# A change to a kernel

A Trainium2 kernel in raw Bass. Each change is traced through the code before it is run; then its result is given, and at the end why.

## The inputs

From the reference program:

~~~python
D_MODEL = 1024
BATCH = 1
SEQ = 512
DEPTH = 1
MIX_WIDTH = D_MODEL
HEAD_DIM = 64
ATT_WIDTH = MIX_WIDTH // 2
ATT_HEADS = ATT_WIDTH // HEAD_DIM
IDX_HEADS = 4
IDX_DIM = HEAD_DIM
TOPK_MAX = 256
Q_BLOCK = 128
ROPE_THETA = 10000.0
INDEXER_SCALE = (IDX_HEADS ** -0.5) * (IDX_DIM ** -0.5)
SSD_WIDTH = MIX_WIDTH - ATT_WIDTH
SSD_HEAD_DIM = 64
SSD_HEADS = SSD_WIDTH // SSD_HEAD_DIM
SSD_GROUPS = 2
D_STATE = 64
CONV_WIDTH = 4
CONV_CH = SSD_WIDTH + 2 * SSD_GROUPS * D_STATE
CHUNK = 128
N_GROUPS_MOE = 4
EXPERTS_PER_GROUP = 4
N_EXPERTS = N_GROUPS_MOE * EXPERTS_PER_GROUP
TOP_K_IN_GROUP = 2
EXPERT_FF = 256
ALPHA = (2 * DEPTH) ** 0.25
BETA = (8 * DEPTH) ** -0.25
LN_EPS = 1e-5
IN_SPLIT_SIZES = (ATT_WIDTH, HEAD_DIM, HEAD_DIM, IDX_HEADS * IDX_DIM, IDX_DIM, IDX_HEADS, SSD_WIDTH, CONV_CH, SSD_HEADS)
IN_WIDTH = sum(IN_SPLIT_SIZES)
IN_SPLIT_POINTS = tuple(int(v) for v in np.cumsum(IN_SPLIT_SIZES)[:-1])
DEPTH_2 = 2
MEM_LEN = 256
RNN_WIDTH = D_MODEL
def setup_inputs(seed=0):
    out = dict(first_inputs(seed))
    for name, value in second_inputs(seed + 1).items():
        if name != "x":
            out[name + "_2"] = value
    return out
def setup_inputs(seed=0):
    import zlib
    import numpy as np
    out = dict(_drawn_inputs(seed))
    spreads = {}
    factors = {'conv_b': 5.777,
     'b_route_group': 18.599,
     'b_route_expert': 8.0,
     'conv_b_2': 6.6,
     'b_rg_2': 200.0,
     'b_ig_2': 64.0,
     'sinks_2': 24.508}
    for name, (base, spread) in spreads.items():
        noise = np.random.default_rng([zlib.crc32(name.encode()), seed]).standard_normal(out[name].shape)
        drawn = base * np.exp(spread * noise) if base else spread * noise
        out[name] = jnp.asarray(drawn.astype(out[name].dtype))
    for name, factor in factors.items():
        out[name] = (out[name] * factor).astype(out[name].dtype)
    return out
~~~

## The kernel

This version passes the check below. Parts that the changes do not touch are left out, as marked.

~~~python
from contextlib import ExitStack
import numpy as np
import concourse.bass as bass
from concourse import mybir
ALU = mybir.AluOpType
ACT = mybir.ActivationFunctionType
F32 = mybir.dt.float32
F32R = mybir.dt.float32r
I32 = mybir.dt.int32
AX = mybir.AxisListType
P = 128
T = 512
NT = T // P
D = 1024
KD = D // P
# ... lines 16 to 21 left out
EXPERTS, GROUPS, FF1 = 16, 4, 256
# ... lines 23 to 27 left out
Q_HEADS2, KV_HEADS2, X_HEADS = 16, 2, 4
FF2 = 2816
# ... lines 30 to 36 stand in the diff
SLABS = L_BASE + LAYERS * N_LAYER
PER_GROUP = EXPERTS // GROUPS
SPILL = 3
BLOCKS = GROUPS + SPILL
# ... lines 41 to 48 stand in the diff
PHASE_SEMS = (
    "params_landed",
# ... lines 51 to 71 left out
    "chunk_products", "state_ready",
    "gate_in", "gate_exp",
# ... lines 74 to 80 stand in the diff
    "r_done", "i_done", "i_used", "tanh_done", "decay_done", "mult2", "mult", "gelu_done",
)
def tables():
# ... lines 84 to 102 left out
    c["cmask"] = np.where(j <= i, 0.0, NEG).astype(np.float32)
    c["cmask_t"] = np.where(j >= i, 0.0, NEG).astype(np.float32)
# ... lines 105 to 110 stand in the diff
    c["cos1"] = np.cos(ang1).T[np.arange(P) % 32].astype(np.float32)
    c["sin1"] = np.sin(ang1).T[np.arange(P) % 32].astype(np.float32)
# ... lines 113 to 117 left out
    return np.ascontiguousarray(np.concatenate([c[n] for n, _ in CONSTS], axis=1))
def build(nc, A, out):
    KB = 1024
    top = [(nc.sbuf_base + 63) // 64 * 64]
    def place(name, shape, dtype=F32, offset=None):
        size = 4 * int(np.prod(shape[1:]))
        if offset is None:
            offset, top[0] = top[0], (top[0] + size + 63) // 64 * 64
# ... lines 126 to 135 stand in the diff
    const = place("const", [P, NCONST])
    gain = place("gain", [P, 2, D])
    gain_f = place("gain_f", [P, 2, KD])
# ... lines 139 to 146 left out
    rdev = place("rdev", [P, NT])
    shift = place("shift", [P, NT])
# ... lines 149 to 155 stand in the diff
    short = place("short", [P, 1])
    sp = place("sp", [P, 8, 32])
# ... lines 158 to 164 left out
    route_b = place("route_b", [P, 20])
    rt = place("rt", [P, NT, 64])
    slots = place("slots", [P, 8])
    slot_no = nc.alloc_sbuf_tensor_at("slot_no", [P, NT], I32, offset=top[0])
    spill_no = nc.alloc_sbuf_tensor_at("spill_no", [P, SPILL], I32, offset=top[0] + 32)
    top[0] += 64
    spill = place("spill", [P, 8, 4])
    arena = top[0]
    consts = {}
    at = 0
    for name, width in CONSTS:
        consts[name] = const[:, at:at + width]
        at += width
    ident = consts["ident"]
    ps = nc.alloc_psum_tensor("ps", [P, 8, 512], F32)
# ... lines 180 to 192 left out
    narrow_f = place("narrow_f", [20, T], F32, 64)
# ... lines 194 to 200 left out
    xsk = place("xsk", [P, NT, 512], F32, 16)
    sq = place("sq", [P, 512], F32, 24)
# ... lines 203 to 224 stand in the diff
    kr = place("kr", [P, T], F32, 16)
    ks = place("ks", [P, 4, T], F32, 40)
# ... lines 227 to 271 left out
    with ExitStack() as ctx:
        def sem(name):
            return ctx.enter_context(nc.semaphore(name))
        s = {name: sem(name) for name in PHASE_SEMS}
# ... lines 276 to 278 left out
        raw_landed = [sem(f"raw_landed{i}") for i in range(RING)]
        hi_done, lo_done, slab_used = sem("hi_done"), sem("lo_done"), sem("slab_used")
        arrived, stored, start, loads_begun = sem("arrived"), sem("stored"), sem("start"), sem("loads_begun")
        first_landed, x_landed = sem("first_landed"), [sem("x_landed0"), sem("x_landed1")]
# ... lines 283 to 289 stand in the diff
            def __init__(self):
                self.n, self.base, self.turns, self.looped = 0, 0, 0, False
# ... lines 292 to 297 left out
        def view(w):
            return w.rearrange("(k p) n -> p k n", p=P)
# ... lines 300 to 306 stand in the diff
            w = view(A["w_in"][0])
            for c0, n in ((Q0, 256), (Q0 + 256, 256), (KV0, 256), (IQ0 + 128, 196)):
                yield from f_pair(w, c0, n)
            for c0 in (XBC0, XBC0 + 256, XBC0 + 512):
                yield from f_pair(w, c0)
# ... lines 312 to 319 stand in the diff
            w = view(A["w_in_2"][l])
            for c0 in [KK0, *range(QQ0, KK0, 256)]:
# ... lines 322 to 336 left out
            for p in range(2):
                yield from f_pair(branch, 256 * p)
# ... lines 339 to 357 stand in the diff
            def load(src):
                slot = slab.n % RING
                if slab.looped or slab.n >= RING:
                    sync.wait_ge(lo_done, slab.at(1 - RING))
                    if slab.looped:
                        sync.sem_inc(loads_begun, 1)
                k, n = src.shape[1], src.shape[2]
                sync.dma_start(w_raw[:, slot, :k * n].rearrange("p (k n) -> p k n", k=k), src)\
                    .then_inc(raw_landed[slot], 16)
                slab.n += 1
            for src in slabs_first():
# ... lines 369 to 380 stand in the diff
                w = A[name][0]
                return w[PER_GROUP * b + j] if b < GROUPS else w[bass.ds(spilled[b - GROUPS] * PER_GROUP + j, 1)][0]
            def load_up(u, half):
                ks_ = slice(4 * half, 4 * half + 4)
# ... lines 385 to 388 left out
                load_pair(pair_of(u, 2), w[:, 0:1, :], w[:, 1:2, :])
            def load_block(b):
# ... lines 391 to 419 stand in the diff
            def low(slot, value):
                pool.wait_ge(hi_done, value)
                pool.tensor_tensor(w_lo[:, slot, :], w_raw[:, slot, :], w_hi[:, slot, :].bitcast(F32),
                                   ALU.subtract).then_inc(lo_done, 1)
# ... lines 424 to 426 left out
                    .then_inc(cleared, 16)
            for n in range(N_FIRST):
# ... lines 429 to 435 stand in the diff
                pool.indirect_dma_start(ysum[:, t, :], None, ys, bass.IndirectOffsetOnAxis(slot_no[:, t:t + 1], 0))\
                    .then_inc(gathered, 16)
# ... lines 438 to 442 left out
        def _(pe):
            slab, phase = Count(), Count()
            used_later = [False]
            def mm(o, a, b, first=True, last=True, inc=None):
                ins = pe.matmul(o, a, b, start=first, stop=last)
                if inc is not None:
                    assert not used_later[0]
                    ins.then_inc(s[inc], 1)
                elif used_later[0]:
                    ins.then_inc(slab_used, 1)
                    used_later[0] = False
                return ins
            def flip(o, a, inc=None):
                n = a.shape[0]
                ins = pe.transpose(o, a, ident[:n, :n])
                if inc is not None:
                    assert not used_later[0]
                    ins.then_inc(s[inc], 1)
                elif used_later[0]:
                    ins.then_inc(slab_used, 1)
                    used_later[0] = False
            def flush():
                if used_later[0]:
                    pe.drain().then_inc(slab_used, 1)
                    used_later[0] = False
# ... lines 468 to 481 left out
            def three_t(o, xh, xl, wh, wl, first, last, inc=None):
                mm(o, xh, wh, first, False)
                mm(o, xh, wl, False, False)
                return mm(o, xl, wh, False, last, inc)
# ... lines 486 to 525 left out
            def narrow(bank, width, follow=False):
                slot = take()
                for k in range(KD):
                    col = k * width
                    if follow:
                        pe.wait_ge(s["lo_ready"], k + 1)
                    three(ps[:, bank, :], w_hi[:, slot, col:col + P], w_lo[:, slot, col:col + P], x_hi[:, k, :],
                          x_lo[:, k, :], k == 0, k == KD - 1, "narrow_products" if k == KD - 1 else None)
                used_later[0] = True
            def narrow_to_tokens(bank, width):
                pe.wait_ge(s["narrow_copied"], 1)
                for t in range(NT):
                    flip(ps[:, bank, t * 32:t * 32 + width], narrow_f[0:width, t * P:t * P + P],
                         "narrow_products" if t == NT - 1 else None)
# ... lines 540 to 675 left out
            to_features(ot1)
# ... lines 677 to 697 stand in the diff
                    pe.wait_ge(s["block_lo"], b + 1)
# ... lines 699 to 710 stand in the diff
                else:
# ... lines 712 to 718 left out
            def down(u):
# ... lines 720 to 723 left out
                pe.wait_ge(s["pair_lo"], n + 1)
                for k in range(2):
                    fk = slice(k * P, k * P + P)
# ... lines 727 to 741 stand in the diff
                    gate_and_up(step, 1)
                    if step % PER_GROUP == 2 and step // PER_GROUP + 1 < BLOCKS:
# ... lines 744 to 749 left out
            with pe.Fori(0, LAYERS) as l:
# ... lines 751 to 760 left out
                def turn(source, evacuated):
                    bank = small_bank()
                    pe.wait_ge(s["evacuated"], evacuated)
# ... lines 764 to 768 left out
                pe.wait_ge(s["evacuated"], 2)
# ... lines 770 to 915 left out
        def _(act):
            slab, phase = Count(), Count()
            links = [0]
            def link(ins):
                links[0] += 1
                ins.then_inc(s["act_link"], 1)
                act.wait_ge(s["act_link"], links[0])
            def barrier():
                act.drain().then_inc(arrived, 1)
                act.wait_ge(go[phase.n % 2], 1)
                act.drain()
                phase.n += 1
                links[0] = 0
            def split(count):
                for _ in range(count):
                    n = slab.n
                    act.wait_ge(raw_landed[n % RING], slab.turns * 16 + 16 * (n // RING + 1))
                    if slab.looped or n >= RING:
                        act.wait_ge(slab_used, slab.at(1 - RING))
                    act.activation(w_hi[:, n % RING, :], w_raw[:, n % RING, :], ACT.Copy).then_inc(hi_done, 1)
                    slab.n += 1
            def load(*pairs):
                for dst, src in pairs:
                    act.dma_start(dst, src).then_inc(s["params_landed"], 16)
            def high_parts(hi, nt=T, affine=None, base=0):
                for k in range(KD):
                    act.wait_ge(s["transposed"], base + k + 1)
                    if affine is None:
# ... lines 944 to 953 stand in the diff
                    act.wait_ge(s["maxima"], u + 1)
                    if u >= 4:
                        act.wait_ge(s["values_read"], u - 3)
                    for h in range(2):
                        act.activation(sc[:, u % 2, h, 0:w], sc[:, u % 2, h, 0:w], ACT.Exp,
                                       bias=nmax[:, u % 4, h:h + 1], accum_out=den[:, u % 4, h:h + 1])\
                           .then_inc(s["probs"], 1)
                exps(0)
                for u, unit in enumerate(units):
# ... lines 963 to 972 left out
                    else:
                        act.wait_ge(s["probs_t"], u + 1)
                        src = ps[:, 4 + u % 2, :].rearrange("p (h n) -> p h n", h=2)
                        act.activation(pt[:, u % 2, :, 0:w], src[:, :, 0:w], ACT.Copy)\
                           .then_inc(s["probs_t_copied"], 1)
            def softplus(e, x, log, u):
                act.wait_ge(s["sp_in"], 1)
                act.activation(e, x, ACT.Exp, scale=-1.0).then_inc(s["sp_exp"], 1)
# ... lines 981 to 987 left out
            def normalise_tiles():
                def normalise(t):
                    act.wait_ge(s["shift_ready"], t + 1)
                    act.activation(res[:, t, :], res[:, t, :], ACT.Identity, scale=rdev[:, t:t + 1],
                                   bias=shift[:, t:t + 1]).then_inc(s["normalised"], 1)
# ... lines 993 to 997 left out
            def norm_high_parts(base=0):
                high_parts(x_hi, affine=lambda k: (gain_f[:, 0, k:k + 1], gain_f[:, 1, k:k + 1]), base=base)
# ... lines 1000 to 1051 left out
            act.wait_ge(s["params_landed"], 16 * 6)
            split(1)
            barrier()
            for c in range(6):
                act.activation(xc1[:, c, :], pf[:, 8 + c, :], ACT.Identity, scale=taps[:, 3, c:c + 1],
                               bias=tap_bias[:, c:c + 1]).then_inc(s["taps0"], 1)
            act.activation(head_in[:, 3, :], head_in[:, 1, :], ACT.Exp).then_inc(s["gate_exp"], 1)
# ... lines 1059 to 1062 left out
            for c in range(4):
                act.wait_ge(s["transposed"], c + 1)
                act.activation(xt1[:, :, c * P:c * P + P], ps[:, c, :].rearrange("p (t n) -> p t n", t=NT),
                               ACT.Copy).then_inc(s["tokens_x"], 1)
# ... lines 1067 to 1069 left out
            act.activation(dec[:, 4, :], dec[:, 0, :], ACT.Exp).then_inc(s["decays"], 1)
            act.activation(dec[:, 5, :], dec[:, 3, :], ACT.Exp).then_inc(s["decays"], 1)
            act.activation(dec_t[:, :], dec[:, 2, :], ACT.Exp).then_inc(s["decays"], 1)
# ... lines 1073 to 1081 left out
            barrier()
            high_parts(oh1, affine=lambda k: (1.0, 0.0) if k < 4 else (norm_w[:, k - 4:k - 3], 0.0))
# ... lines 1084 to 1108 stand in the diff
                    act.wait_ge(s["both_full"], PER_GROUP * (b - 1))
                act.activation(xb_h[:, b % 2, :].rearrange("p (a n) -> p a n", a=2), ps[:, 5:7, :], ACT.Copy)\
                   .then_inc(s["block_hi"], 1)
            def block_store(b):
                act.wait_ge(s["down_done"], PER_GROUP * (b + 1))
                if b:
                    act.wait_ge(block_stored, 16 * b)
                act.activation(yb[:, :].rearrange("p (a n) -> p a n", a=2), ps[:, 2:4, :], ACT.Copy)\
# ... lines 1117 to 1126 stand in the diff
                if u >= 2:
                    act.wait_ge(s["hidden_unit"], u - 1)
                act.activation(esg[:, u % 2, :], ps[:, u % 2, 0:256], ACT.Silu).then_inc(s["silu_unit"], 1)
# ... lines 1130 to 1137 left out
                act.activation(eh[:, u % 2, :], ps[:, 4, 0:256], ACT.Copy).then_inc(s["hidden_h"], 1)
                if step + 1 < UNITS:
                    pair_high(pair_of(step + 1, 0))
                    pair_high(pair_of(step + 1, 1))
# ... lines 1142 to 1148 stand in the diff
                slab.enter(l * N_LAYER, l * (N_LAYER // RING))
                end = slab.n + N_LAYER
# ... lines 1151 to 1158 left out
                act.wait_ge(s["params_landed"], 16 * 6)
                softplus(lam[:, 2, :], lam[:, 1, :], lam[:, 4, :], lam[:, 3, :])
                for j in range(10):
                    act.wait_ge(s["products"], NT + j + 1)
                    dst = qf[:, j - 2, :] if j >= 2 else (kr[:, :] if j == 0 else vr[:, :])
                    act.activation(dst, ps[:, (j % 6), :], ACT.Copy).then_inc(s["evacuated"], 1)
                    if j % 2:
                        split(2)
                for x in range(len(UNITS2) + 4):
                    if x < len(UNITS2):
                        w = width2(UNITS2[x])
                        act.wait_ge(s["maxima"], x + 1)
                        for h in range(2):
                            act.activation(sc2[:, x % 4, h, 0:w + 1], sc2[:, x % 4, h, 0:w + 1], ACT.Exp,
                                           bias=nmax[:, x % 4, h:h + 1], accum_out=den[:, x % 4, h:h + 1])\
                               .then_inc(s["probs"], 1)
                    u = x - 1
                    if 0 <= u < len(UNITS2):
                        w = width2(UNITS2[u])
                        act.wait_ge(s["sums_inverted"], u + 1)
                        act.activation(sc2[:, u % 4, 1, 0:w], sc2[:, u % 4, 1, 0:w], ACT.Copy,
                                       scale=rden[:, u % 4, 1:2]).then_inc(s["divided_too"], 1)
                    u = x - 2
                    if 0 <= u < len(UNITS2):
# ... lines 1183 to 1186 left out
                        src = ps[:, 4 + u % 2, :].rearrange("p (h n) -> p h n", h=2)
# ... lines 1188 to 1321 left out
                act.wait_ge(s["params_landed"], 16 * 8)
# ... lines 1323 to 1327 left out
        def _(dve):
            phase = Count()
            links = [0]
            def link(ins):
                links[0] += 1
                ins.then_inc(s["dve_link"], 1)
                dve.wait_ge(s["dve_link"], links[0])
            def barrier():
                dve.wait_ge(arrived, 2)
                dve.drain()
# ... lines 1338 to 1340 left out
                dve.drain().then_inc(go[phase.n % 2], 1)
                phase.n += 1
                links[0] = 0
            def low_parts(hi, lo, source, nt=T, base=0):
                for k in range(KD):
                    dve.wait_ge(s["hi_ready"], base + k + 1)
                    dve.tensor_tensor(lo[:, k, 0:nt], source(k), hi[:, k, 0:nt].bitcast(F32), ALU.subtract)\
# ... lines 1348 to 1355 stand in the diff
                return v.unsqueeze(2).broadcast_to([v.shape[0], v.shape[1], n])
            def attention(units, width, sc, mask_of, scale, out_of, by_head=False):
                def front(u):
# ... lines 1359 to 1363 left out
                    dst, src = sc[:, u % 2, :, 0:w], ps[:, 2 * (u % 2):2 * (u % 2) + 2, 0:w]
                    mask = mask_of(unit)
                    if mask is None:
                        dve.tensor_scalar(dst, src, scale, None, ALU.mult).then_inc(s["scores_read"], 1)
# ... lines 1368 to 1371 left out
                    dve.tensor_reduce(high, dst, AX.X, ALU.max, negate=True).then_inc(s["maxima"], 1)
# ... lines 1373 to 1473 left out
                link(dve.tensor_tensor(ix[:, i - 1, w - P:w], ix[:, i - 1, w - P:w], consts["cmask"], ALU.add))
            link(dve.tensor_copy(mb[:, 0, 0:P], consts["cmask"]))
# ... lines 1476 to 1535 left out
            for c in range(NT):
# ... lines 1537 to 1551 left out
                for g in range(S_GROUPS):
                    ins = dve.tensor_tensor(heads(yt[:, 256 * g:256 * g + 256], 4), heads(ps[:, 5 + 2 * g, 0:256], 4),
# ... lines 1554 to 1564 left out
            dve.wait_ge(s["deviation"], 1)
            link(dve.reciprocal(rdev[:, :], dev[:, :]))
# ... lines 1567 to 1585 stand in the diff
                link(dve.tensor_reduce(best, logits, AX.X, ALU.max))
                link(dve.tensor_tensor(onehot, logits, one4(best, 4), ALU.is_equal))
# ... lines 1588 to 1595 left out
            dve.tensor_tensor(g_exp, g_log, one4(g_max, 4), ALU.subtract).then_inc(s["gate_in"], 1)
# ... lines 1597 to 1601 left out
            dve.tensor_tensor(total, before[:, NT - 1, :], g_hot[:, NT - 1, :], ALU.add).then_inc(s["group_hot"], 1)
            dve.wait_ge(s["counted"], 1)
            upto, of_group, spare = spill[:, 0, :], spill[:, 1, :], spill[:, 2, :]
            place_no, tmp4 = slots[:, 0:4], rt[:, :, 40:44]
# ... lines 1606 to 1620 left out
            link(dve.tensor_tensor(slots[:, 4:8], slots[:, 4:8], over, ALU.mult))
            link(dve.tensor_tensor(place_no, place_no, slots[:, 4:8], ALU.add))
# ... lines 1623 to 1633 stand in the diff
                link(dve.tensor_tensor(e_tmp, rt[:, :, 4 + 4 * g:8 + 4 * g], one4(rt[:, :, 28 + g:29 + g], 4), ALU.mult))
                link(dve.tensor_tensor(e_log, e_log, e_tmp, ALU.add))
            m1, m2, hot1, hot2, e12 = rt[:, :, 21:22], rt[:, :, 22:23], rt[:, :, 40:44], rt[:, :, 44:48], rt[:, :, 52:53]
            first_of_best(e_log, m1, hot1)
            link(dve.tensor_scalar(e_tmp, hot1, NEG, None, ALU.mult))
# ... lines 1639 to 1644 stand in the diff
            link(dve.tensor_scalar(w1, e12, 1.0, None, ALU.add))
            link(dve.tensor_tensor(w1, w1, gsum, ALU.mult))
            link(dve.reciprocal(w1, w1))
# ... lines 1648 to 1670 stand in the diff
                dve.wait_ge(s["silu_unit"], u + 1)
# ... lines 1672 to 1679 left out
                dve.tensor_tensor(el[:, u % 2, :], ps[:, 4, 0:256], eh[:, u % 2, :].bitcast(F32), ALU.subtract)\
                   .then_inc(s["hidden_l"], 1)
# ... lines 1682 to 1687 stand in the diff
                dve.scalar_tensor_tensor(res[:, t, :], res[:, t, :], ALPHA1, ysum[:, t, :], ALU.mult, ALU.add)\
                   .then_inc(s["summed"], 1)
# ... lines 1690 to 1696 stand in the diff
                softplus_end(lam[:, 0, :], lam[:, 2, :], lam[:, 3, :], lam[:, 4, :], lam[:, 5, :], lam[:, 6, :])
# ... lines 1698 to 1700 left out
                def turn(n, raw, dst):
# ... lines 1702 to 1706 left out
                    dve.tensor_tensor(dst, vbuf[:, 0, :], vbuf[:, 1, :], ALU.add).then_inc(s["turned"], 1)
# ... lines 1708 to 1770 left out
                for j in range(8):
                    dve.wait_ge(s["taps0"], j + 1)
                    for back in (1, 2, 3):
                        ins = dve.scalar_tensor_tensor(xc2[:, j, back:T], t4[:, j % 4, 0:T - back],
# ... lines 1775 to 1791 left out
                def low(j):
                    dve.wait_ge(s["hi_ready"], 8 + j + 1)
# ... lines 1794 to 1805 left out
                for p in range(4):
                    b = 4 * (p % 2)
                    for c in range(2):
                        j = 2 * p + c
                        dve.wait_ge(s["evacuated"], j + 1)
# ... lines 1811 to 1814 left out
                        dve.tensor_tensor(mg[:, j, :], mg[:, j, :], vbuf[:, c, :], ALU.add).then_inc(s["chunk_ready"], 1)
                    for j in (2 * p, 2 * p + 1):
                        dve.wait_ge(s["hi_ready"], j + 1)
# ... lines 1818 to 1824 stand in the diff
                attention(UNITS3, width3, sc3, lambda unit: None, 256 ** -0.5,
# ... lines 1826 to 1832 stand in the diff
                    for p in range(n // 2):
# ... lines 1834 to 1858 left out
            dve.wait_ge(s["normalised"], NT)
            residual_gain()
            dve.drain().then_inc(finished, 1)
# ... lines 1862 to 1887 left out
~~~

## The check

Each version is built for the chip and then run in the instruction-level simulator with its race detector on. The run must end, and the outputs must be finite and agree with the reference within bounds. A version can fail by a data race, a semaphore race, a deadlock, NaN or inf, wrong values, a read of memory that it has not written, or a refusal by the build. The simulator fills memory that was never written with NaN and refuses most reads of bytes that still belong to an earlier tile.

## Change 1, to the kernel above

~~~diff
--- before.py
+++ after.py
@@ -30,7 +30,7 @@
 XR0, GR0, QQ0, KK0, VV0, GRNN0, GATT0 = 0, 1024, 2048, 3072, 3200, 3328, 4352
 SLAB, RING = 1024, 3
 TAIL = 2
-N_FIRST = 28
+N_FIRST = 27
 N_LAYER = 168
 FF_HALVES = ((0, 12), (12, 10))
 L_BASE = N_FIRST
@@ -41,8 +41,9 @@
 UNITS = BLOCKS * PER_GROUP
 ROW = D + PER_GROUP
 PAIR = 2 * SLAB
+RAWS, SPLITS = 6, 4
 CONSTS = [("ident", 128), ("rot1", 128), ("dup", 128), ("duprot", 128), ("rot2", 128), ("swap", 128),
-          ("tri", 128), ("cmask", 128), ("cmask_t", 128), ("swamask", 256), ("one", 128),
+          ("tri", 128), ("cmask", 128), ("cmask_t", 128), ("swamask", 256), ("one", 128), ("count", 128),
           ("cos1", T), ("sin1", T), ("cos2", T), ("sin2", T)]
 NCONST = sum(n for _, n in CONSTS)
 LAYER_BARRIERS = 6
@@ -74,7 +75,7 @@
     "gates_full", "ups_full",
     "silu_done", "hidden", "hidden_hi", "hidden_lo",
     "first_half_summed",
-    "group_hot", "counted", "slots_ready",
+    "group_hot", "counted", "chosen", "slots_ready", "first_gates", "first_gates_copied",
     "pair_hi", "pair_lo", "pair_used",
     "both_full", "silu_unit", "hidden_unit", "hidden_turned", "hidden_h", "hidden_l", "down_done",
     "block_turned", "block_hi", "block_lo", "block_out",
@@ -105,6 +106,7 @@
     w = np.arange(2 * P)[None, :]
     c["swamask"] = np.where((w > i) & (w <= i + P), 0.0, NEG).astype(np.float32)
     c["one"] = np.ones((P, P), np.float32)
+    c["count"] = np.broadcast_to(j, (P, P)).astype(np.float32)
     pos = np.arange(T, dtype=np.float32)
     inv1 = np.float32(10000.0) ** (-np.arange(0, HD, 2, dtype=np.float32) / np.float32(HD))
     ang1 = (pos[:, None] * inv1[None, :]).astype(np.float32)
@@ -126,10 +128,12 @@
         else:
             offset = arena + int(offset * KB)
         return nc.alloc_sbuf_tensor_at(name, shape, dtype, offset=offset)
+    ring_at = top[0]
     w_raw = place("w_raw", [P, RING, SLAB])
     w_hi = place("w_hi", [P, RING, SLAB], F32R)
     w_lo = place("w_lo", [P, RING, SLAB], F32R)
-    res = place("res", [P, NT, D])
+    rows = place("rows", [P, NT, ROW])
+    res = rows[:, :, 0:D]
     x_at = top[0]
     x_hi = place("x_hi", [P, KD, T], F32R)
     x_lo = place("x_lo", [P, KD, T], F32R)
@@ -149,7 +153,6 @@
     nmax = place("nmax", [P, 4, 2])
     den = place("den", [P, 4, 2])
     rden = place("rden", [P, 4, 2])
-    vbuf_at = top[0]
     vbuf = place("vbuf", [P, 2, T])
     iw = place("iw", [P, NT, I_HEADS])
     top8 = place("top8", [P, 8])
@@ -203,22 +206,23 @@
     xdec = place("xdec", [P, NT, 512], F32, 38)
     oh1 = place("oh1", [P, KD, T], F32R, 0)
     ol1 = place("ol1", [P, KD, T], F32R, 16)
-    pair_raw = place("pair_raw", [P, RING, PAIR], F32, 0)
-    pair_h = place("pair_h", [P, RING, PAIR], F32R, 24)
-    pair_l = place("pair_l", [P, RING, PAIR], F32R, 48)
-    xblk = place("xblk", [P, 2, ROW], F32, 72)
-    esg = place("esg", [P, 2, 256], F32, 80.5)
-    ehd = place("ehd", [P, 2, 256], F32, 82.5)
-    eh = place("eh", [P, 2, 256], F32R, 84.5)
-    el = place("el", [P, 2, 256], F32R, 86.5)
-    yb = place("yb", [P, D], F32, 88.5)
-    early = x_at - arena
-    xrow = place("xrow", [P, NT, ROW], F32, early / KB)
-    ysum = place("ysum", [P, NT, D], F32, early / KB)
-    xb_h = place("xb_h", [P, 2, D], F32R, early / KB + 16.125)
-    xb_l0 = place("xb_l0", [P, D], F32R, early / KB + 24.125)
-    xb_l1 = place("xb_l1", [P, D], F32R, (vbuf_at - arena) / KB)
-    xb_l = (xb_l0, xb_l1)
+    below = (ring_at - arena) / KB
+    pair_raw = [place(f"pair_raw{i}", [P, PAIR], F32, 8 * i if i < 2 else below + 8 * (i - 2)) for i in range(RAWS)]
+    pair_h = place("pair_h", [P, SPLITS, PAIR], F32R, 16)
+    pair_l = place("pair_l", [P, SPLITS, PAIR], F32R, 48)
+    yb = place("yb", [P, D], F32, 80)
+    sel = place("sel", [P, NT, P], F32, 84)
+    route_w = place("route_w", [P, KD, 20], F32, 86)
+    early = (x_at - arena) / KB
+    xt = place("xt", [P, KD, T], F32, early)
+    xblk = place("xblk", [P, 2, ROW], F32, early)
+    esg = place("esg", [P, 2, 256], F32, early + 8.0625)
+    ehd = place("ehd", [P, 2, 256], F32, early + 10.0625)
+    eh = place("eh", [P, 2, 256], F32R, early + 12.0625)
+    el = place("el", [P, 2, 256], F32R, early + 14.0625)
+    ysum = place("ysum", [P, NT, D], F32, early)
+    xb_h = place("xb_h", [P, 2, D], F32R, early + 16.125)
+    xb_l = place("xb_l", [P, 2, D], F32R, early + 24.125)
     xs = nc.dram_tensor("xs", (BLOCKS * P, ROW), F32, kind="Internal").ap()
     ys = nc.dram_tensor("ys", (BLOCKS * P, D), F32, kind="Internal").ap()
     qf = place("qf", [P, 8, T], F32, 0)
@@ -283,7 +287,8 @@
         go = [sem("go_even"), sem("go_odd")]
         finished = sem("finished")
         blanked, cleared, scattered, block_stored, gathered = sem("blanked"), sem("cleared"), sem("scattered"), sem("block_stored"), sem("gathered")
-        pair_landed = [sem(f"pair_landed{i}") for i in range(RING)]
+        pair_landed = [sem(f"pair_landed{i}") for i in range(RAWS)]
+        pairs_read = sem("pairs_read")
         block_landed = [sem("block_landed0"), sem("block_landed1")]
         block = ctx.enter_context(nc.Block())
         class Count:
@@ -300,7 +305,7 @@
         def f_pair(v, c0, width=256):
             for h in range(2):
                 yield v[:, 4 * h:4 * h + 4, c0:c0 + width]
-        def rows(v, ks_, c0=0):
+        def rows_of(v, ks_, c0=0):
             for k in ks_:
                 yield v[:, k:k + 1, c0:c0 + D]
         def slabs_first():
@@ -312,8 +317,7 @@
             yield w[:, :, DT0:DT0 + 8]
             for h in range(4):
                 yield w[:, 2 * h:2 * h + 2, Z0:Z0 + 512]
-            yield from rows(view(A["w_out"][0]), range(KD))
-            yield view(A["w_route"][0])
+            yield from rows_of(view(A["w_out"][0]), range(KD))
         def pair_of(u, part):
             return (3 * u - 1 + part if u else part) if part < 2 else 3 * u + 4 - (u == UNITS - 1) * 2
         def layer_slabs(l):
@@ -339,19 +343,19 @@
             for p in range(2, 4):
                 yield from f_pair(w, gate + 256 * p)
                 yield from f_pair(branch, 256 * p)
-            yield from rows(view(A["w_out_2"][l]), range(KD))
+            yield from rows_of(view(A["w_out_2"][l]), range(KD))
             for p in range(4):
                 yield from f_pair(view(A["cq_w_2"][l]), 256 * p)
             for p in range(4):
                 yield from f_pair(view(A["ckv_w_2"][l]), 256 * p)
-            yield from rows(view(A["ckv_w_2"][l]), range(KD), D)
-            yield from rows(view(A["co_w_2"][l]), range(KD))
+            yield from rows_of(view(A["ckv_w_2"][l]), range(KD), D)
+            yield from rows_of(view(A["co_w_2"][l]), range(KD))
             wi, wo = view(A["ffn_wi_2"][l]), view(A["ffn_wo_2"][l])
             for c0, n in FF_HALVES:
                 for p in range(n // 2):
                     yield from f_pair(wi, 128 * c0 + 256 * p)
                     yield from f_pair(wi, FF2 + 128 * c0 + 256 * p)
-                yield from rows(wo, range(c0, c0 + n))
+                yield from rows_of(wo, range(c0, c0 + n))
         @block.sync
         def _(sync):
             slab = Count()
@@ -369,12 +373,12 @@
                 load(src)
             assert slab.n == N_FIRST
             def load_pair(n, *halves):
-                if n >= RING:
-                    sync.wait_ge(s["pair_lo"], n - RING + 1)
+                if n >= RAWS:
+                    sync.wait_ge(s["pair_lo"], n - RAWS + 1)
                 for i, src in enumerate(halves):
                     k = src.shape[1]
-                    sync.dma_start(pair_raw[:, n % RING, i * SLAB:i * SLAB + SLAB].rearrange("p (k n) -> p k n", k=k), src)\
-                        .then_inc(pair_landed[n % RING], 16)
+                    sync.dma_start(pair_raw[n % RAWS][:, i * SLAB:i * SLAB + SLAB].rearrange("p (k n) -> p k n", k=k), src)\
+                        .then_inc(pair_landed[n % RAWS], 16)
             spilled = []
             def weights_of(name, u):
                 b, j = u // PER_GROUP, u % PER_GROUP
@@ -391,29 +395,31 @@
                 if b >= 2:
                     sync.wait_ge(s["hidden_unit"], PER_GROUP * (b - 1))
                 sync.dma_start(xblk[:, b % 2, :], xs[b * P:b * P + P, :]).then_inc(block_landed[b % 2], 16)
-            sync.wait_ge(slab_used, N_FIRST - 1)
+            sync.wait_ge(slab_used, N_FIRST)
             load_up(0, 0)
             load_up(0, 1)
             load_up(1, 0)
-            sync.wait_ge(scattered, 16 * NT)
-            load_block(0)
-            for b in range(SPILL):
-                spilled.append(sync.value_load(spill_no[0:1, b:b + 1], min_val=0, max_val=GROUPS - 1))
             load_up(1, 1)
             for u in range(UNITS):
                 load_down(u)
+                if u == 0:
+                    sync.wait_ge(scattered, 16 * NT)
+                    for b in range(SPILL):
+                        spilled.append(sync.value_load(spill_no[0:1, b:b + 1], min_val=0, max_val=GROUPS - 1))
+                    load_block(1)
                 if u + 2 < UNITS:
                     load_up(u + 2, 0)
                     load_up(u + 2, 1)
-                if u % PER_GROUP == 1 and u // PER_GROUP + 1 < BLOCKS:
+                if u % PER_GROUP == 1 and 2 <= u // PER_GROUP + 1 < BLOCKS:
                     load_block(u // PER_GROUP + 1)
+            sync.wait_ge(pairs_read, 1)
             with sync.Fori(0, LAYERS) as l:
                 slab.enter(l * N_LAYER)
                 for src in layer_slabs(l):
                     load(src)
             assert slab.n == L_BASE + N_LAYER, slab.n
             sync.wait_ge(finished, 1)
-            sync.dma_start(out[0].rearrange("(t p) d -> p t d", p=P), res[:, :, :]).then_inc(stored, 16)
+            sync.dma_start(out[0].rearrange("(t p) d -> p t d", p=P), res).then_inc(stored, 16)
             sync.wait_ge(stored, 16)
         @block.gpsimd
         def _(pool):
@@ -429,7 +435,7 @@
                 low(n % RING, n + 1)
             pool.wait_ge(s["slots_ready"], 1)
             for t in range(NT):
-                pool.indirect_dma_start(xs, bass.IndirectOffsetOnAxis(slot_no[:, t:t + 1], 0), xrow[:, t, :], None)\
+                pool.indirect_dma_start(xs, bass.IndirectOffsetOnAxis(slot_no[:, t:t + 1], 0), rows[:, t, :], None)\
                     .then_inc(scattered, 16)
             pool.wait_ge(block_stored, 16 * BLOCKS)
             for t in range(NT):
@@ -677,21 +683,37 @@
             barrier()
             rows_t(oh1, ol1, KD)
             normed_to_features()
-            narrow(0, 20, follow=True)
-            flush()
-            narrow_to_tokens(7, 20)
+            pe.wait_ge(s["hi_ready"], NT)
+            for k in range(KD):
+                pe.wait_ge(s["hi_ready"], k + 1)
+                for t in range(NT):
+                    mm(ps[:, t, 0:20], xt[:, k, t * P:t * P + P], route_w[:, k, :], k == 0, k == KD - 1,
+                       "narrow_products" if k == KD - 1 and t == NT - 1 else None)
             pe.wait_ge(s["group_hot"], 1)
             hot, before, total = (rt[:, :, c:c + 4] for c in (28, 32, 36))
             mm(ps[:, 6, 0:16], consts["tri"], hot, True, False)
             mm(ps[:, 6, 0:16], consts["one"], before, False, True)
             mm(ps[:, 6, 16:20], consts["one"], total[:, 0, :], inc="counted")
+            def of_chunk(row, k):
+                return row.rearrange("q (p k) -> q k p", k=KD)[:, k, :]
+            def block_bank(k):
+                return ps[:, 5 + k // 4, (k % 4) * P:(k % 4) * P + P]
+            def choose_first():
+                pe.wait_ge(s["chosen"], 1)
+                for k in range(KD):
+                    for t in range(NT):
+                        mm(block_bank(k), of_chunk(res[:, t, :], k), sel[:, t, :], t == 0, t == NT - 1,
+                           "block_turned" if k == KD - 1 and t == NT - 1 else None)
+            def choose_first_gates():
+                pe.wait_ge(s["slots_ready"], 1)
+                for t in range(NT):
+                    mm(ps[:, 7, 0:PER_GROUP], sel[:, t, :], rows[:, t, D:ROW], t == 0, t == NT - 1,
+                       "first_gates" if t == NT - 1 else None)
             def turn_block(b):
-                pe.wait_ge(block_landed[b % 2], 16 * (b // 2 + 1))
-                if b:
-                    pe.wait_ge(s["block_lo"], b)
+                pe.wait_ge(block_landed[b % 2], 16 * ((b - 1) // 2 + 1 if b % 2 else b // 2))
+                pe.wait_ge(s["block_lo"], b)
                 for k in range(KD):
-                    flip(ps[:, 5 + k // 4, (k % 4) * P:(k % 4) * P + P], xblk[:, b % 2, k * P:k * P + P],
-                         "block_turned" if k == KD - 1 else None)
+                    flip(block_bank(k), of_chunk(xblk[:, b % 2, 0:D], k), "block_turned" if k == KD - 1 else None)
             def gate_and_up(u, half):
                 b, n = u // PER_GROUP, pair_of(u, half)
                 if half == 0:
@@ -699,12 +721,12 @@
                     if u >= 2:
                         pe.wait_ge(s["hidden_unit"], u - 1)
                 pe.wait_ge(s["pair_lo"], n + 1)
-                wh, wl = (w[:, n % RING, :].rearrange("p (g k n) -> p k g n", g=2, k=4) for w in (pair_h, pair_l))
+                wh, wl = (w[:, n % SPLITS, :].rearrange("p (g k n) -> p k g n", g=2, k=4) for w in (pair_h, pair_l))
                 for kk in range(4):
                     k = 4 * half + kk
                     xk = slice(k * P, k * P + P)
                     o = ps[:, u % 2, :].rearrange("p (g n) -> p g n", g=2)
-                    ins = three_t(o, xb_h[:, b % 2, xk], xb_l[b % 2][:, xk], wh[:, kk], wl[:, kk], k == 0, k == 7,
+                    ins = three_t(o, xb_h[:, b % 2, xk], xb_l[:, b % 2, xk], wh[:, kk], wl[:, kk], k == 0, k == 7,
                                   "both_full" if k == 7 else None)
                 if half == 0:
                     ins.then_inc(s["pair_used"], 1)
@@ -727,15 +749,17 @@
                     for half in range(2):
                         wk = slice(k * SLAB + 512 * half, k * SLAB + 512 * half + 512)
                         final = k == 1 and half == 1
-                        ins = three_t(ps[:, 2 + half, :], eh[:, u % 2, fk], el[:, u % 2, fk], pair_h[:, n % RING, wk],
-                                      pair_l[:, n % RING, wk], j == 0 and k == 0, j == PER_GROUP - 1 and k == 1,
+                        ins = three_t(ps[:, 2 + half, :], eh[:, u % 2, fk], el[:, u % 2, fk], pair_h[:, n % SPLITS, wk],
+                                      pair_l[:, n % SPLITS, wk], j == 0 and k == 0, j == PER_GROUP - 1 and k == 1,
                                       "down_done" if final else None)
             def free_pair():
                 pe.drain().then_inc(s["pair_used"], 1)
-            turn_block(0)
+            choose_first()
             for step in range(UNITS + 1):
                 if step < UNITS:
                     gate_and_up(step, 0)
+                if step == 0:
+                    choose_first_gates()
                 if step:
                     turn_hidden(step - 1)
                 if step < UNITS:
@@ -944,10 +968,8 @@
                         act.activation(hi[:, k, 0:nt], ps[:, k, 0:nt], ACT.Copy).then_inc(s["hi_ready"], 1)
                         continue
                     g, b = affine(k)
-                    if k >= 2:
-                        act.wait_ge(s["lo_ready"], base + k - 1)
-                    link(act.activation(vbuf[:, k % 2, 0:nt], ps[:, k, 0:nt], ACT.Identity, scale=g, bias=b))
-                    act.activation(hi[:, k, 0:nt], vbuf[:, k % 2, 0:nt], ACT.Copy).then_inc(s["hi_ready"], 1)
+                    link(act.activation(ps[:, k, 0:nt], ps[:, k, 0:nt], ACT.Identity, scale=g, bias=b))
+                    act.activation(hi[:, k, 0:nt], ps[:, k, 0:nt], ACT.Copy).then_inc(s["hi_ready"], 1)
             def attention(units, width, sc, pt, by_head=False):
                 def exps(u):
                     w = width(units[u])
@@ -1084,25 +1106,19 @@
             barrier()
             act.wait_ge(cleared, 16 * BLOCKS)
             load_norm("ln1_g", "ln1_b", 0)
-            load((route_b[:, :], A["b_route"][0].partition_broadcast(P)))
-            split(KD - TAIL)
+            load((route_b[:, :], A["b_route"][0].partition_broadcast(P)), (route_w[:, :, :], view(A["w_route"][0])))
+            split(N_FIRST - slab.n)
             normalise_tiles()
-            act.wait_ge(s["params_landed"], 16 * 5)
-            norm_high_parts()
-            act.wait_ge(s["narrow_products"], 1)
-            act.activation(narrow_f[:, :], ps[0:20, 0, :], ACT.Copy).then_inc(s["narrow_copied"], 1)
-            act.wait_ge(s["narrow_products"], 2)
-            act.activation(rt[:, :, 0:20], ps[:, 7, 0:P].rearrange("p (t n) -> p t n", t=NT)[:, :, 0:20], ACT.Copy)\
-               .then_inc(s["evacuated"], 1)
-            act.wait_ge(s["gate_in"], 1)
-            act.activation(rt[:, :, 24:28], rt[:, :, 24:28], ACT.Exp).then_inc(s["gate_exp"], 1)
-            act.wait_ge(s["gate_in"], 2)
-            act.activation(rt[:, :, 52:53], rt[:, :, 52:53], ACT.Exp).then_inc(s["gate_exp"], 1)
+            act.wait_ge(s["params_landed"], 16 * 6)
+            for k in range(KD):
+                act.wait_ge(s["transposed"], k + 1)
+                act.activation(xt[:, k, :], ps[:, k, :], ACT.Identity, scale=gain_f[:, 0, k:k + 1],
+                               bias=gain_f[:, 1, k:k + 1]).then_inc(s["hi_ready"], 1)
             def pair_high(n):
-                act.wait_ge(pair_landed[n % RING], 32 * (n // RING + 1))
-                if n >= RING:
-                    act.wait_ge(s["pair_used"], n - RING + 1)
-                act.activation(pair_h[:, n % RING, :], pair_raw[:, n % RING, :], ACT.Copy).then_inc(s["pair_hi"], 1)
+                act.wait_ge(pair_landed[n % RAWS], 32 * (n // RAWS + 1))
+                if n >= SPLITS:
+                    act.wait_ge(s["pair_used"], n - SPLITS + 1)
+                act.activation(pair_h[:, n % SPLITS, :], pair_raw[n % RAWS][:, :], ACT.Copy).then_inc(s["pair_hi"], 1)
             def block_high(b):
                 act.wait_ge(s["block_turned"], b + 1)
                 if b >= 2:
@@ -1117,10 +1133,17 @@
                    .then_inc(s["block_out"], 1)
                 act.wait_ge(s["block_out"], b + 1)
                 act.dma_start(ys[b * P:b * P + P, :], yb[:, :]).then_inc(block_stored, 16)
-            for n in range(RING):
-                pair_high(n)
+            pair_high(0)
             block_high(0)
-            pair_high(RING)
+            pair_high(1)
+            pair_high(2)
+            act.wait_ge(s["gate_in"], 1)
+            act.activation(rt[:, :, 24:28], rt[:, :, 24:28], ACT.Exp).then_inc(s["gate_exp"], 1)
+            act.wait_ge(s["gate_in"], 2)
+            act.activation(rt[:, :, 52:53], rt[:, :, 52:53], ACT.Exp).then_inc(s["gate_exp"], 1)
+            pair_high(3)
+            act.wait_ge(s["first_gates"], 1)
+            act.activation(xblk[:, 0, D:ROW], ps[:, 7, 0:PER_GROUP], ACT.Copy).then_inc(s["first_gates_copied"], 1)
             for step in range(1, UNITS + 1):
                 u = step - 1
                 act.wait_ge(s["both_full"], u + 1)
@@ -1142,7 +1165,7 @@
             block_store(BLOCKS - 1)
             assert slab.n == L_BASE, slab.n
             load_norm("ln2_g", "ln2_b", 0)
-            act.wait_ge(s["params_landed"], 16 * 9)
+            act.wait_ge(s["params_landed"], 16 * 10)
             barrier()
             normalise_tiles()
             with act.Fori(0, LAYERS) as l:
@@ -1348,8 +1371,6 @@
                        .then_inc(s["lo_ready"], 1)
             def from_banks(nt=T):
                 return lambda k: ps[:, k, 0:nt]
-            def from_vbuf(k):
-                return vbuf[:, k % 2, :]
             def heads(v, n):
                 return v.rearrange("p (h n) -> p h n", h=n)
             def wide(v, n):
@@ -1567,19 +1588,19 @@
             for c in range(NT):
                 dve.tensor_scalar(ot1[:, c, 512:D], ot1[:, c, 512:D], rdev[:, c:c + 1], None, ALU.mult)
             barrier()
-            low_parts(oh1, ol1, from_vbuf)
+            low_parts(oh1, ol1, from_banks())
             barrier()
             layer_norm(ALPHA1)
-            low_parts(x_hi, x_lo, from_vbuf)
-            dve.wait_ge(s["normalised"], NT)
+            dve.wait_ge(s["transposed"], KD)
+            dve.wait_ge(s["hi_ready"], 1)
             for t in range(NT):
                 ins = dve.tensor_tensor(res[:, t, :], res[:, t, :], gain[:, 0, :], ALU.mult)
             link(ins)
             for t in range(NT):
                 ins = dve.tensor_tensor(res[:, t, :], res[:, t, :], gain[:, 1, :], ALU.add)
             link(ins)
-            dve.wait_ge(s["evacuated"], 1)
-            link(dve.tensor_tensor(rt[:, :, 0:20], rt[:, :, 0:20],
+            dve.wait_ge(s["narrow_products"], 1)
+            link(dve.tensor_tensor(rt[:, :, 0:20], ps[:, 0:NT, 0:20],
                                    route_b[:, :].unsqueeze(1).broadcast_to([P, NT, 20]), ALU.add))
             one4 = lambda v, n: v.broadcast_to([P, NT, n])
             def first_of_best(logits, best, onehot):
@@ -1623,11 +1644,21 @@
             link(dve.scalar_tensor_tensor(place_no, rt[:, :, 60], -float(P), place_no, ALU.mult, ALU.add))
             link(dve.tensor_scalar(place_no, place_no, 4.0 * P - 1.0, None, ALU.add))
             link(dve.tensor_copy(slot_no[:, :], place_no))
-            for j in range(SPILL):
-                link(dve.tensor_scalar(spill[:, 6, :], upto, j + 0.5, None, ALU.is_lt))
-                link(dve.tensor_reduce(spill[:, 7, j:j + 1], spill[:, 6, :], AX.X, ALU.add))
-            link(dve.tensor_scalar(spill[:, 7, 0:SPILL], spill[:, 7, 0:SPILL], float(GROUPS - 1), None, ALU.min))
-            link(dve.tensor_copy(spill_no[:, :], spill[:, 7, 0:SPILL]))
+            for t in range(NT):
+                ins = dve.tensor_scalar(sel[:, t, :], consts["count"], place_no[:, t:t + 1], None, ALU.is_equal)
+            ins.then_inc(s["chosen"], 1)
+            def pair_low(n):
+                dve.wait_ge(s["pair_hi"], n + 1)
+                dve.tensor_tensor(pair_l[:, n % SPLITS, :], pair_raw[n % RAWS][:, :], pair_h[:, n % SPLITS, :].bitcast(F32),
+                                  ALU.subtract).then_inc(s["pair_lo"], 1)
+            def block_low(b):
+                dve.wait_ge(s["block_hi"], b + 1)
+                dve.tensor_tensor(xb_l[:, b % 2, :].rearrange("p (a n) -> p a n", a=2), ps[:, 5:7, :],
+                                  xb_h[:, b % 2, :].bitcast(F32).rearrange("p (a n) -> p a n", a=2), ALU.subtract)\
+                   .then_inc(s["block_lo"], 1)
+            pair_low(0)
+            block_low(0)
+            pair_low(1)
             e_log, e_tmp = rt[:, :, 32:36], rt[:, :, 36:40]
             link(dve.tensor_tensor(e_log, rt[:, :, 4:8], one4(rt[:, :, 28:29], 4), ALU.mult))
             for g in range(1, GROUPS):
@@ -1639,6 +1670,11 @@
             link(dve.tensor_tensor(e_tmp, e_tmp, e_log, ALU.add))
             first_of_best(e_tmp, m2, hot2)
             dve.tensor_tensor(e12, m2, m1, ALU.subtract).then_inc(s["gate_in"], 1)
+            for j in range(SPILL):
+                link(dve.tensor_scalar(spill[:, 6, :], upto, j + 0.5, None, ALU.is_lt))
+                link(dve.tensor_reduce(spill[:, 7, j:j + 1], spill[:, 6, :], AX.X, ALU.add))
+            link(dve.tensor_scalar(spill[:, 7, 0:SPILL], spill[:, 7, 0:SPILL], float(GROUPS - 1), None, ALU.min))
+            link(dve.tensor_copy(spill_no[:, :], spill[:, 7, 0:SPILL]))
             dve.wait_ge(s["gate_exp"], 2)
             gsum, w1, w2 = rt[:, :, 53:54], rt[:, :, 54:55], rt[:, :, 55:56]
             link(dve.tensor_reduce(gsum, g_exp, AX.X, ALU.add))
@@ -1648,23 +1684,10 @@
             link(dve.tensor_tensor(w2, w1, e12, ALU.mult))
             link(dve.tensor_tensor(hot1, hot1, one4(w1, 4), ALU.mult))
             link(dve.tensor_tensor(hot2, hot2, one4(w2, 4), ALU.mult))
-            for t in range(NT):
-                dve.tensor_copy(xrow[:, t, 0:D].rearrange("q (k p) -> q p k", k=KD),
-                                res[:, t, :].rearrange("q (p k) -> q p k", k=KD))
-            dve.tensor_tensor(xrow[:, :, D:ROW], hot1, hot2, ALU.add).then_inc(s["slots_ready"], 1)
-            def pair_low(n):
-                dve.wait_ge(s["pair_hi"], n + 1)
-                dve.tensor_tensor(pair_l[:, n % RING, :], pair_raw[:, n % RING, :], pair_h[:, n % RING, :].bitcast(F32),
-                                  ALU.subtract).then_inc(s["pair_lo"], 1)
-            def block_low(b):
-                dve.wait_ge(s["block_hi"], b + 1)
-                dve.tensor_tensor(xb_l[b % 2][:, :].rearrange("p (a n) -> p a n", a=2), ps[:, 5:7, :],
-                                  xb_h[:, b % 2, :].bitcast(F32).rearrange("p (a n) -> p a n", a=2), ALU.subtract)\
-                   .then_inc(s["block_lo"], 1)
-            for n in range(RING):
-                pair_low(n)
-            block_low(0)
-            pair_low(RING)
+            dve.tensor_tensor(rows[:, :, D:ROW], hot1, hot2, ALU.add).then_inc(s["slots_ready"], 1)
+            pair_low(2)
+            pair_low(3)
+            dve.wait_ge(s["first_gates_copied"], 1)
             for step in range(1, UNITS + 1):
                 u = step - 1
                 b, j = u // PER_GROUP, u % PER_GROUP
@@ -1682,6 +1705,7 @@
                 if step + 1 < UNITS:
                     pair_low(pair_of(step + 1, 0))
                     pair_low(pair_of(step + 1, 1))
+            dve.drain().then_inc(pairs_read, 1)
             barrier()
             def add_experts(t):
                 dve.wait_ge(gathered, 16 * NT)
@@ -1690,7 +1714,7 @@
             layer_norm(1.0, in_banks=False, add=add_experts)
             norm_links = links[0]
             with dve.Fori(0, LAYERS) as l:
-                low_parts(x_hi, x_lo, from_vbuf)
+                low_parts(x_hi, x_lo, from_banks())
                 dve.wait_ge(s["params_landed"], 16 * 6)
                 link(dve.tensor_scalar(lam[:, 0, :], lam[:, 0, :], -1.0, None, ALU.mult))
                 softplus_start(lam[:, 0, :], lam[:, 1, :])
@@ -1818,7 +1842,7 @@
                         dve.tensor_tensor(ml[:, j, :], mg[:, j, :], mh[:, j, :].bitcast(F32), ALU.subtract)
                 barrier()
                 layer_norm(ALPHA2)
-                low_parts(x_hi, x_lo, from_vbuf)
+                low_parts(x_hi, x_lo, from_banks())
                 residual_gain()
                 low_parts(mem_h, mem_l, from_banks(MEM), nt=MEM, base=KD)
                 barrier()
@@ -1826,7 +1850,7 @@
                           lambda unit: heads(ot3[:, unit[0], 512 * unit[1]:512 * unit[1] + 512], 2))
                 low_parts(oh3, ol3, from_banks())
                 layer_norm(ALPHA2)
-                low_parts(x_hi, x_lo, from_vbuf, base=KD)
+                low_parts(x_hi, x_lo, from_banks(), base=KD)
                 residual_gain()
                 pairs = 0
                 for half, (c0, n) in enumerate(FF_HALVES):
~~~

### Trace

1. The diff, hunk by hunk.
- Constants: `N_FIRST` 28→27, `RAWS, SPLITS = 6, 4`, a `count` table. New semaphores `chosen`, `first_gates`, `first_gates_copied`, `pairs_read`; `pair_landed` has 6 entries.
- Placement: `rows` [P,4,1028] with `res` as a view. `pair_raw` is six buffers: two at arena 0 and 8 KB, four over the ring. `pair_h` 16–48, `pair_l` 48–80, `yb` 80, `sel` 84, `route_w` 86. `xt`, `xblk`, `esg`, `ehd`, `eh`, `el`, `ysum`, `xb_h`, `xb_l` lie at `early`.
- Sync: pair loads modulo `RAWS`, block 0 no longer loaded, a wait on `pairs_read`.
- Pool: scatters from `rows`.
- PE: router product from `xt`, `choose_first`, `choose_first_gates`, new `turn_block` counts.
- ACT: affine in place in PSUM, `route_w` load, `xt` writes, reordered pair splits, `params_landed` totals.
- DVE: `from_banks()` replaces `from_vbuf`; router reads PSUM; `sel`; pair and block lows moved up; spill numbers moved.

2. `N_FIRST`. The slab `yield view(A["w_route"][0])` is gone, so 28−1=27. Sync waits `slab_used` at 27, so every first-layer slab has been consumed before `pair_raw[2..5]` overwrite the ring. The ring holds 3·3·4096 = 36 KB; four buffers of 8 KB take 32 KB. It fits.

3. Pair buffers. Pair 6 reuses raw slot 0 after `pair_lo` reaches 6−6+1=1, the low part of pair 0, which follows its high part. Pair 4 reuses split slot 0 after `pair_used` reaches 1. `pair_landed` for n=6 needs 32·2=64 from four 16s. All consistent. At the end `dve.drain().then_inc(pairs_read, 1)` stands behind the last `pair_low`, and sync waits on it before refilling the ring.

4. Router. PE waits `hi_ready` 4 before writing banks 0–3, which ACT has then read, and `hi_ready` k+1 for each `xt[:, k]`. `route_w` is waited for by ACT through `params_landed` 16·6 before it raises `hi_ready`. DVE reads `ps[:, 0:NT, 0:20]` after `narrow_products`, raised by the last of the in-order matmuls. One PSUM input, legal. `gate_and_up(0)` writes bank 0 only after `pair_lo` 1, which DVE issues later than that linked read. Closed.

5. Does DVE overwrite `res` too early? It waits `transposed` KD, so PE has read the normalised rows, and `hi_ready` 1, behind the parameters. Closed.

6. First block. `sel` compares `count` with `place_no`, then `chosen` releases `choose_first`. Each bank region has groups of t=0..3 completed in turn. A later `first_mm` clears bits of finished columns only, and data stay. Gates: `slots_ready` follows `rows[:, :, D:ROW]`; bank 7 is then copied to `xblk[:, 0, D:ROW]`, and DVE waits `first_gates_copied`. Chunk order: the old `xrow` put feature p·8+k at k·128+p, and `of_chunk` picks the same set. Closed.

7. Block counts. b=1 waits block_landed[1] at 16·(0+1)=16; b=2 waits [0] at 16·1, its first load; b=3 at 32; b=6 at 48. Block 0 raises none. Consistent. `load_block(1)` writes `xblk[:,1]` after `scattered`, which follows `slots_ready` and so the last read of `xt`. `spill_no` is written before `slots_ready`, ahead of `value_load`. Closed.

8. Space at `early`, in bytes from `x_at`. `x_hi` is 4·8·512 = 16384 and `x_lo` the same, so they end at 32768. The placement hunk covers old lines 126–135 and ends with `x_lo`; the next line is `const = place("const", [P, NCONST])`. 32768 is a multiple of 64, so `const` begins at exactly 32768.
- `xt`, `ysum`: 0–16384.
- `xblk`: 8224 bytes, below 8256 where `esg` begins. `el` ends at 14.0625·1024+2048 = 16448, below `xb_h` at 16512.
- `xb_h`: 16512–24704.
- `xb_l`: [P, 2, D] takes 8192 bytes from 24.125·1024 = 24704, ending at 32896.

Is that inside `x_lo`? No: 32896−32768 = 128 bytes run into `const`. Before, `xb_l0` took only 4096 bytes and `xb_l1` lay at `vbuf_at`.

9. What are those bytes? `CONSTS` begins with `("ident", 128)`, so they are `ident[:, 0:32]`. They belong to `xb_l[:, 1, 992:1024]`. `block_low(0)` writes 24704–28800 and does no harm. `block_low(1)` writes 28800–32896, replacing 32 columns of the identity with subtraction remainders, small finite numbers. The build does not object to overlap in itself: the kernel aliases buffers by explicit offsets throughout.

10. Who reads `ident` afterwards? `flip` is `pe.transpose(o, a, ident[:n, :n])`, used by `turn_block(2)` onwards, `turn_hidden`, and the transposes of the second layer stack. The TensorE page of the Trainium skill gives the transpose as `out = in.T @ identity`. By that formula, with columns 0–31 near zero, the output columns 0–31 would be near zero instead of the tokens' data: tokens 0–31 of each tile of `turn_block` and `turn_hidden` would lose their features and hidden values. Nothing printed reloads `const`. By that formula the damage would persist to the output.

11. Is the write also a race with a PE flip? `block_low(1)` waits `block_hi` 2, which follows `block_turned` 2, which PE raises after `turn_block(1)` and every earlier flip. Later flips in `turn_hidden(u)` need the hidden products from DVE. The place of `block_low` in the DVE step loop is left out; in the omitted lines 1672–1679, ahead of `el`, it can stand before the next `hidden_unit` increment, which would order the write. A race is possible there, not shown.

12. `from_banks()` for `x_hi`: DVE now reads bank k after `hi_ready`, where it read `vbuf`. PE's next write to bank k must then follow `lo_ready`. For the first-layer `oh1` a barrier follows. For the layer loop the PE waits are left out, so a bank race there is open, not shown. ACT rewriting PSUM in place in fp32 is legal, and `link` orders its two steps.

13. Would the corruption make NaN? The remainders are finite, and with the row maximum subtracted finite scores give nonzero sums. Normalisation works on `res`, which keeps its real rows. Finite output is the likelier result.

14. Weighing: the certain fault is `xb_l[:, 1]` overrunning into `ident` at the first odd block, which no wait can repair. Races from unseen lines are only possible. The forecast is finite wrong values.

Verdict before the run: it gives wrong values (chance of passing: 4 in 100).

### Result

The version failed with a data race.

~~~text
RaceCondition: Single-core race (core 0)
READ(const_55) without proper synchronization with prior op WRITE(xb_l_134) which is DVE instruction #475, but this READ is only synchronized with DVE instructions through #473.
Prior Instruction I-14273 : DVE TensorTensor wait:S[block_hi]>=2 out=[dt.float32r@xb_l_134_set+1024:[[2048, 128], [1, 1024]]] in=[dt.float32@ps_set+2560:[[4096, 128], [1, 1024]], dt.float32@xb_h_133_set+1024:[[2048, 128], [1, 1024]]] op=AluOpType.subtract  update:S[block_lo]++1
Current Instruction I-3706 :  PE Matmult wait:S[hidden_l]>=2 out=[dt.float32@ps_set+2048:[[4096, 128], [1, 128]]] in=[dt.float32@const_55_set:[[3712, 128], [1, 128]], dt.float32@ehd_129_set:[[512, 128], [1, 128]]] start_tensor_calc=True stop_tensor_calc=True is_transpose=True tile_size=(128, 128) tile_position=(0, 0) 
~~~

## Trying a fix

Steps 8 and 9 found this overlap; step 11 left the race open. Write I-14273 is `block_low(1)` at `xb_l_134_set+1024`. Read I-3706 is a transpose reading `const_55` (`ident`), synchronised only through DVE #473, not #475. `xb_l` must end by `x_lo`'s end.

~~~diff
--- before.py
+++ after.py
@@ -220,8 +220,8 @@
     ehd = place("ehd", [P, 2, 256], F32, early + 10.0625)
     eh = place("eh", [P, 2, 256], F32R, early + 12.0625)
-    el = place("el", [P, 2, 256], F32R, early + 14.0625)
+    el = place("el", [P, 2, 256], F32R, 87)
     ysum = place("ysum", [P, NT, D], F32, early)
-    xb_h = place("xb_h", [P, 2, D], F32R, early + 16.125)
-    xb_l = place("xb_l", [P, 2, D], F32R, early + 24.125)
+    xb_h = place("xb_h", [P, 2, D], F32R, early + 16)
+    xb_l = place("xb_l", [P, 2, D], F32R, early + 24)
     xs = nc.dram_tensor("xs", (BLOCKS * P, ROW), F32, kind="Internal").ap()
     ys = nc.dram_tensor("ys", (BLOCKS * P, D), F32, kind="Internal").ap()
~~~

`xb_h` then takes 16–24 KB from `x_at` and `xb_l` 24–32 KB, ending where `const` begins. `eh` ends at 14.0625 KB. `el` at 87–89 KB clears `route_w`, which ends at 86.625 KB, and lies in space that the old `el` and `yb` used in this phase. No semaphore changes. The remaining risk is a bank race in the layer loop, where `from_banks()` reads PSUM later and the PE waits are left out. Chance of passing: 76 in 100.

The patched version passed the check.

The run confirms that with `xb_l` ending at 32768 and `el` at 87 the version passes; the patched version was not run on a chip. The patch cures the overlap by placement and adds no wait. It gives up no part of the change, only `el`'s place beside `eh`. The pass covers the three moved buffers together, and the printed `early` placements show no other one running past `x_lo`.

## Why change 1 failed

A read must be ordered after a prior write to the same bytes; the rule comes from the message. No wait serves this pair, because `const` was meant to be read-only. Before the change `xb_l0` ended at 28800, inside `x_lo`, and `xb_l1` lay in `vbuf`.

A chip would be harmed too: the overwritten identity spoils every transpose that reads it after the write, even one that a wait orders behind it, since the TensorE page of the Trainium skill gives `out = in.T @ identity`.

The trace in hindsight. Steps 8 and 9 found the overlap correctly. Step 11 stopped short: it places the write after `turn_block(1)` "and every earlier flip", and leaves the race as "possible there, not shown". For later flips it relied on the write possibly standing before the next `hidden_unit` increment, and did not ask about a flip that an earlier increment had already released. A flip is unordered with the write if neither waits, directly or through another engine, for the other; the reported read is such a flip, its waits on DVE all met by increments raised before the write.

The printed code gave a ground for suspicion: the only PE waits on `block_lo` it shows in the expert blocks are in `turn_block` and `gate_and_up`, though the body of `turn_hidden` is left out. `ident` is shared by every flip, so a misplaced write to it could hardly be ordered with all of them. Step 14 then ranked wrong values first, though the run ended at the race. Wrong values from the damaged identity were not observed in a run.

Step 12's open bank race did not appear: the patched version keeps those `from_banks()` lines and passed.

To carry over. When buffers placed by explicit offsets are regrouped, add each end in bytes against the next allocation. If a write spills into a constant that another engine reads throughout, look for a wait in both directions before forecasting wrong values over a race.
